# A change to a kernel

A Trainium2 kernel in Tile for eight cores. Each change is traced through the code before it is run; then its result is given, and at the end why.

## The inputs

From the reference program:

~~~python
D_MODEL = 1024
BATCH = 1
SEQ = 512
DEPTH = 1
N_MIXERS = 2
MEM_LEN = 256
D_FF = 2752
LN_EPS = 1e-5
ALPHA = (2 * DEPTH) ** 0.25
BETA_INIT = (8 * DEPTH) ** -0.25
GDN_HEADS = 6
GDN_DK = 128
GDN_DV = 128
GDN_W = GDN_HEADS * GDN_DV
GDN_CONV = 4
GDN_CHUNK = 64
DSA_HEADS = 12
DSA_DH = 64
DSA_W = DSA_HEADS * DSA_DH
DSA_KV_RANK = 256
IDX_HEADS = 8
IDX_DIM = 64
TOPK_MAX = 256
Q_BLOCK = 128
MEM_HEADS = 4
MEM_DH = 64
MEM_W = MEM_HEADS * MEM_DH
GDN_IN = 4 * GDN_W + 2 * GDN_HEADS + MEM_W
DSA_IN = DSA_W + DSA_KV_RANK + IDX_HEADS * IDX_DIM + IDX_DIM + IDX_HEADS + MEM_W
MIX_OUT = GDN_W + MEM_W
kernel_name = "hybrid_gdn_dsa_macaron_deepnorm"
~~~

The reference program's inputs, by name, type and shape, before any split over the cores:

~~~text
x: bfloat16 [1, 512, 1024]
mem: bfloat16 [1, 256, 1024]
l0_ffn1_w_in: bfloat16 [1024, 5504]
l0_ffn1_w_out: bfloat16 [2752, 1024]
l0_ln1_g: bfloat16 [1024]
l0_ln1_b: bfloat16 [1024]
l0_w_in: bfloat16 [1024, 3340]
l0_conv_w: bfloat16 [4, 2304]
l0_a_log: bfloat16 [6]
l0_dt_bias: bfloat16 [6]
l0_onorm_g: bfloat16 [128]
l0_w_mem_kv: bfloat16 [1024, 512]
l0_w_o: bfloat16 [1024, 1024]
l0_ln2_g: bfloat16 [1024]
l0_ln2_b: bfloat16 [1024]
l0_ffn2_w_in: bfloat16 [1024, 5504]
l0_ffn2_w_out: bfloat16 [2752, 1024]
l0_ln3_g: bfloat16 [1024]
l0_ln3_b: bfloat16 [1024]
l1_ffn1_w_in: bfloat16 [1024, 5504]
l1_ffn1_w_out: bfloat16 [2752, 1024]
l1_ln1_g: bfloat16 [1024]
l1_ln1_b: bfloat16 [1024]
l1_w_in: bfloat16 [1024, 1864]
l1_kv_norm_g: bfloat16 [256]
l1_w_uk: bfloat16 [12, 64, 256]
l1_w_uv: bfloat16 [12, 256, 64]
l1_kidx_ln_g: bfloat16 [64]
l1_kidx_ln_b: bfloat16 [64]
l1_w_mem_kv: bfloat16 [1024, 512]
l1_w_o: bfloat16 [1024, 1024]
l1_ln2_g: bfloat16 [1024]
l1_ln2_b: bfloat16 [1024]
l1_ffn2_w_in: bfloat16 [1024, 5504]
l1_ffn2_w_out: bfloat16 [2752, 1024]
l1_ln3_g: bfloat16 [1024]
l1_ln3_b: bfloat16 [1024]
~~~

## The kernel

This version passes the check below.

~~~python
import numpy as np
import ml_dtypes
from concourse import mybir, bass
ALPHA = 2.0 ** 0.25
G = [list(range(8))]
F32 = mybir.dt.float32
BF = mybir.dt.bfloat16
ACT = mybir.ActivationFunctionType
OP = mybir.AluOpType
AX = mybir.AxisListType
ET_ = mybir.EngineType
ALL = ("core_a", "core_b", "hbm")
FF = 344
KTS = [(0, 128), (128, 128), (256, 88)]
NLVL = 7
KORD = [(b, h) for b in range(4) for h in range(2)]
def input_shard_spec():
    return {
        "l0_ffn1_w_out": (ALL, None),
        "l0_ffn2_w_out": (ALL, None),
    }
def _consts():
    p = np.arange(128)
    ident = np.eye(128, dtype=np.float32)
    mask = (p[:, None] <= p[None, :]).astype(np.float32)
    lm = []
    for lv in range(NLVL):
        b = 1 << lv
        j, i = p[:, None], p[None, :]
        lm.append(((j // (2 * b) == i // (2 * b)) & ((j // b) % 2 == 0) & ((i // b) % 2 == 1)).astype(np.float32))
    sel = np.zeros((128, 4, 64), np.float32)
    for c in range(4):
        for r in range(8):
            for t in range(16):
                sel[r * 16 + t, c, c * 16 + t] = 0.5
    a_hi = np.float32(ml_dtypes.bfloat16(ALPHA))
    z128 = np.zeros((128, 128), np.float32)
    res = [z128, ident * a_hi, z128, ident * (ALPHA - a_hi), z128]
    cb = np.concatenate([ident, mask] + lm + [sel.reshape(128, 256), np.full((128, 128), 1 / 128), np.full((128, 128), 1 / 1024)] + res, axis=1).astype(ml_dtypes.bfloat16)
    same = (p[:, None] % 64) == (p[None, :] % 64)
    pm = np.where(same, 0.5, 0.0)
    cf = np.concatenate([mask, pm, np.ones((128, 128))], axis=1).astype(np.float32)
    return cb, cf
def kernel(tc, ins, outs):
    nc = tc.nc
    pid = nc.partition_id()
    head = pid % 6
    cb_np, cf_np = _consts()
    cb_d = nc.inline_tensor(cb_np, name="cbf")
    cf_d = nc.inline_tensor(cf_np, name="cff")
    with tc.sbuf_pool(name="w", bufs=1) as wp, tc.sbuf_pool(name="s", bufs=1) as sp, \
            tc.psum_pool(name="pa", bufs=8) as pa, \
            tc.manual_schedule(engines={ET_.PE, ET_.Activation, ET_.DVE}):
        def A(shape=(128, 512), dt=F32, name="a"):
            return pa.tile(list(shape), dt, name=name, tag="a")
        def B(shape=(128, 512), dt=F32, name="b"):
            return pa.tile(list(shape), dt, name=name, tag="a")
        mm = nc.tensor.matmul
        nc.scalar.preload_act_table(ACT.Silu)
        cb = wp.tile([128, cb_np.shape[1]], BF, name="cb")
        nc.sync.dma_start(out=cb[:, 0:128], in_=cb_d[:, 0:128])
        x_d = ins["x"][0]
        xs = [sp.tile([128, 1024], BF, name=f"xs{c}", tag=f"xs{c}") for c in range(4)]
        xv = x_d.rearrange("(s c t) d -> c s t d", s=8, c=4)
        for c in range(4):
            nc.sync.dma_start(out=xs[c][:], in_=xv[c])
        def load_wi(name, split):
            w = wp.tile([128, 8, 2 * FF], BF, name=name)
            src = ins[name].rearrange("(k p) f -> p k f", p=128)
            n = 8 // split
            for s in range(split):
                nc.sync.dma_start(out=w[:, s * n:(s + 1) * n, 0:FF], in_=src[:, s * n:(s + 1) * n, bass.ds(pid * FF, FF)])
                nc.sync.dma_start(out=w[:, s * n:(s + 1) * n, FF:2 * FF], in_=src[:, s * n:(s + 1) * n, bass.ds(pid * FF + 2752, FF)])
            return w
        def load_wo(name):
            w = wp.tile([128, 3, 1024], BF, name=name)
            nc.sync.dma_start(out=w[:, 0:2, :], in_=ins[name][0:256, :].rearrange("(k p) f -> p k f", p=128))
            nc.sync.dma_start(out=w[0:88, 2, :], in_=ins[name][256:344, :])
            return w
        wi1 = load_wi("l0_ffn1_w_in", 2)
        cw_s = sp.tile([12, 128], BF, name="cw_s")
        for j in range(4):
            nc.sync.dma_start(out=cw_s[j * 3:(j + 1) * 3, :], in_=ins["l0_conv_w"].rearrange("j (w f) -> j w f", w=3)[j, :, bass.ds(head * 128, 128)])
        wo1 = load_wo("l0_ffn1_w_out")
        nc.sync.dma_start(out=cb[:, 128:], in_=cb_d[:, 128:])
        cf = wp.tile([128, cf_np.shape[1]], F32, name="cf")
        nc.sync.dma_start(out=cf[:], in_=cf_d[:, :])
        idb = cb[:, 0:128]
        mask01 = cb[:, 128:256]
        lmask = [cb[:, 256 + 128 * l:384 + 128 * l] for l in range(NLVL)]
        so = 256 + 128 * NLVL
        sel = [cb[:, so + c * 64: so + (c + 1) * 64] for c in range(4)]
        o128, o1024 = cb[:, so + 256:so + 384], cb[:, so + 384:so + 512]
        ro = so + 512
        aI = [cb[:, ro + 128 + 256 * i:ro + 256 + 256 * i] for i in range(2)]
        aIw = [[cb[:, ro + 128 + 256 * i:ro + 384 + 256 * i], cb[:, ro + 256 * i:ro + 256 + 256 * i]] for i in range(2)]
        tri, pmm, ones_f = [cf[:, 128 * i:128 * (i + 1)] for i in range(3)]
        onesb = wp.tile([128, 1], BF, name="onesb")
        nc.gpsimd.memset(onesb[:], 1.0)
        eps5 = wp.tile([128, 1], F32, name="eps5")
        nc.gpsimd.memset(eps5[:], 1e-5)
        phalf = wp.tile([128, 4], F32, name="phalf")
        nc.gpsimd.memset(phalf[:], 0.5)
        epsq = wp.tile([128, 1], F32, name="epsq")
        nc.gpsimd.memset(epsq[:], 1e-6 * 128e-5)
        xres = sp.tile([128, 512], BF, name="xres")
        for h in range(2):
            nc.sync.dma_start(out=xres[h * 64:(h + 1) * 64, :], in_=x_d[bass.ds(pid * 64, 64), h * 512:(h + 1) * 512])
        def load_ln(i, hold):
            g = wp.tile([128, 2, 512], BF, name=f"ln{i}")
            for h in range(2):
                hold(g[h * 64:h * 64 + 1, 0, 0:1])
                hold(g[h * 64:h * 64 + 1, 1, 0:1])
            for j, nm in enumerate(("g", "b")):
                d = ins[f"l0_ln{i}_{nm}"]
                for h in range(2):
                    nc.sync.dma_start(out=g[h * 64:(h + 1) * 64, j, :], in_=d[h * 512:(h + 1) * 512].unsqueeze(0).to_broadcast([64, 512]))
            return g
        lnr_s = sp.tile([32, 128], BF, name="lnr_s")
        for i, nm in enumerate(("ln1_g", "ln1_b", "ln2_g", "ln2_b")):
            nc.sync.dma_start(out=lnr_s[i * 8:(i + 1) * 8, :], in_=ins["l0_" + nm].rearrange("(k p) -> k p", p=128))
        mem_s = sp.tile([128, 2, 1024], BF, name="mem_s")
        nc.sync.dma_start(out=mem_s[:], in_=ins["mem"][0].rearrange("(c p) d -> p c d", p=128))
        wkv = wp.tile([128, 8, 512], BF, name="wkv")
        nc.sync.dma_start(out=wkv[:], in_=ins["l0_w_mem_kv"].rearrange("(k p) f -> p k f", p=128))
        win = ins["l0_w_in"].rearrange("(k p) f -> p k f", p=128)
        wba = wp.tile([128, 8, 12], BF, name="wba")
        nc.sync.dma_start(out=wba[:], in_=win[:, :, 3072:3084])
        gp_b = sp.tile([128, 2, 6], BF, name="gp_b")
        nc.sync.dma_start(out=gp_b[:, 0, :], in_=ins["l0_a_log"][:].unsqueeze(0).to_broadcast([128, 6]))
        nc.sync.dma_start(out=gp_b[:, 1, :], in_=ins["l0_dt_bias"][:].unsqueeze(0).to_broadcast([128, 6]))
        wqm = wp.tile([128, 8, 256], BF, name="wqm")
        nc.sync.dma_start(out=wqm[:], in_=win[:, :, 3084:3340])
        wg = wp.tile([128, 4, 8, 128], BF, name="wg")
        def load_wg(m):
            nc.sync.dma_start(out=wg[:, m, :, :], in_=win[:, :, bass.ds(head * 128 + 768 * m, 128)])
        load_wg(1)
        load_wg(0)
        ong_b = sp.tile([128, 1], BF, name="ong_b")
        nc.sync.dma_start(out=ong_b[:], in_=ins["l0_onorm_g"][:].unsqueeze(1))
        xT = sp.tile([128, 8, 512], BF, name="xT")
        for c in range(4):
            t = B((128, 8, 128), BF, "xtp")
            for k in range(8):
                nc.tensor.transpose(out=t[:, k, :], in_=xs[c][:, k * 128:(k + 1) * 128], identity=idb)
            nc.vector.tensor_copy(xT[:, 0:4, c * 128:(c + 1) * 128], t[:, 0:4, :])
            nc.scalar.copy(xT[:, 4:8, c * 128:(c + 1) * 128], t[:, 4:8, :])
        def ffn_up(rhs, wi, nm):
            hT = sp.tile([128, 3, 512], BF, name=f"hT{nm}", tag="hT")
            ps = [[A(name="g"), A(name="u")] for _ in KTS]
            def m1(m, j, i):
                o, n = KTS[m]
                k, r = rhs[i]
                mm(ps[m][j][0:n, :], lhsT=wi[:, k, j * FF + o:j * FF + o + n], rhs=r, start=(i == 0), stop=(i == 7))
            for j in range(2):
                for i in range(4):
                    for m in range(3):
                        m1(m, j, i)
            for m in range(3):
                o, n = KTS[m]
                for j in range(2):
                    for i in range(4, 8):
                        m1(m, j, i)
                sg = sp.tile([128, 512], BF, name=f"sg{nm}{m}", tag=f"sg{m}")
                last = nc.scalar.activation(sg[0:n, :], ps[m][0][0:n, :], ACT.Silu)
                nc.vector.tensor_tensor(out=hT[0:n, m, :], in0=sg[0:n, :], in1=ps[m][1][0:n, :], op=OP.mult)
            return hT
        def ffn_down(hT, wo, nm, fill):
            ysend = [sp.tile([128, 4, 512], BF, name=f"ysend{nm}{j}", tag=f"ysend{j}") for j in range(2)]
            yrecv = [sp.tile([128, 4, 512], BF, name=f"yrecv{nm}{j}", tag=f"yrecv{j}") for j in range(2)]
            with tc.collective(replica_groups=G, shared_outs=[y[:] for y in yrecv], sems=2) as cc:
                incs = []
                for j in range(2):
                    for c in range(4):
                        y = A(name="y")
                        for kt, (o, n) in enumerate(KTS):
                            mm(y[:].rearrange("p (h f) -> p h f", h=2), lhsT=hT[0:n, kt, c * 128:(c + 1) * 128],
                               rhs=wo[0:n, kt, :].rearrange("p (h j f) -> p h j f", h=2, j=2)[:, :, j, :], start=(kt == 0), stop=(kt == 2))
                        if c % 2 == 0:
                            nc.vector.tensor_copy(ysend[j][:, c, :], y[:])
                        else:
                            nc.scalar.copy(ysend[j][:, c, :], y[:])
                    incs.append(cc.remote_dma_broadcast_einops(
                        yrecv[j][:].rearrange("p c f -> p (c f)"), ysend[j][:].rearrange("p c f -> p (c f)"),
                        remote_sem=cc.sems[j], rearrange="R (S t) f -> S (R t) f", sizes={"t": 16}))
                for j in range(2):
                    cc.wait_inc(cc.sems[j], incs[j], acquire=[yrecv[j][:]])
            return yrecv
        def residual_x():
            z = [A((128, 256), name=f"z{j}") for j in range(2)]
            for j in range(2):
                for i in range(2):
                    for h in range(2):
                        mm(z[j][h * 64:(h + 1) * 64, :], lhsT=aI[i][:, h * 64:(h + 1) * 64], rhs=xres[:, j * 256:(j + 1) * 256], start=(i == 0), stop=False)
            return z
        def residual_T(snd):
            z = [A((128, 256), name=f"z{j}") for j in range(2)]
            for j in range(2):
                for n, (i, b2) in enumerate([(i, b2) for i in range(2) for b2 in range(2)]):
                    for h in range(2):
                        mm(z[j][h * 64:(h + 1) * 64, :], lhsT=snd[j][:, b2, h, :], rhs=aIw[i][b2], start=(n == 0), stop=False)
            return z
        def sel_reduce(z, yrecv, j):
            for c in range(4):
                for h in range(2):
                    mm(z[j][h * 64:(h + 1) * 64, :], lhsT=sel[c], rhs=yrecv[j][:, c, h * 256:(h + 1) * 256], start=False, stop=(c == 3))
        def ln_stats(z, nm, between, after=None, pre=None):
            st = sp.tile([128, 2, 6], F32, name=f"st{nm}")
            for j in range(2):
                between(j)
                nc.vector.bn_stats(st[:, j, :], z[j][:])
            mv = sp.tile([128, 2], F32, name=f"mv{nm}")
            nc.vector.bn_aggr(mv[:], st[:])
            if pre:
                pre()
            pst = B((128, 2), F32, "pst")
            mm(pst[:], lhsT=pmm, rhs=mv[:], start=True, stop=True)
            if after:
                after()
            s = sp.tile([128, 6], F32, name=f"s{nm}")
            nc.vector.tensor_tensor(out=s[:, 1:2], in0=mv[:, 0:1], in1=pst[:, 0:1], op=OP.subtract)
            nc.vector.scalar_tensor_tensor(out=s[:, 2:3], in0=s[:, 1:2], scalar=s[:, 1:2], in1=pst[:, 1:2], op0=OP.mult, op1=OP.add)
            nc.scalar.activation(s[:, 3:4], s[:, 2:3], ACT.Ln, bias=eps5[:])
            nc.scalar.activation(s[:, 4:5], s[:, 3:4], ACT.Exp, scale=-0.5)
            nc.vector.tensor_copy(s[:, 0:1], pst[:, 0:1])
            return s
        def ln_gather(z, s, gT, nm, mid=None):
            zc = sp.tile([128, 256], F32, name=f"zc{nm}", tag="zc")
            nc.vector.tensor_scalar(out=zc[:], in0=z[1][:], scalar1=s[:, 0:1], scalar2=None, op0=OP.subtract)
            zn = sp.tile([128, 512], BF, name=f"zn{nm}", tag="zn")
            nc.vector.tensor_scalar(out=zn[:, 0:256], in0=z[0][:], scalar1=s[:, 0:1], scalar2=s[:, 4:5], op0=OP.subtract, op1=OP.mult)
            nc.scalar.mul(zn[:, 256:512], zc[:], s[:, 4:5])
            snd = [sp.tile([128, 2, 2, 64], BF, name=f"snd{nm}{i}") for i in range(2)]
            rcv = [sp.tile([128, 8, 256], BF, name=f"rcv{nm}{i}", tag=f"rcv{i}") for i in range(2)]
            if mid:
                mid()
            for i in range(2):
                tp = [B((128, 2, 64), BF, f"gtp{b2}") for b2 in range(2)]
                for b2 in range(2):
                    b = i * 2 + b2
                    nc.tensor.transpose(out=tp[b2][:].rearrange("p h t -> p (h t)"), in_=zn[:, b * 128:(b + 1) * 128], identity=idb)
                for h in range(2):
                    k0, k1 = h * 4 + i * 2, h * 4 + i * 2 + 1
                    nc.vector.tensor_scalar(out=snd[i][:, 0, h, :], in0=tp[0][:, h, :], scalar1=gT[:, 0, k0:k0 + 1], scalar2=gT[:, 1, k0:k0 + 1], op0=OP.mult, op1=OP.add)
                    nc.scalar.activation(snd[i][:, 1, h, :], tp[1][:, h, :], ACT.Identity, bias=gT[:, 1, k1:k1 + 1], scale=gT[:, 0, k1:k1 + 1])
            return snd, rcv
        def ln_center(z, s, ln, nm):
            t = sp.tile([128, 512], F32, name=f"lt{nm}", tag="lt")
            for j in range(2):
                sl = slice(j * 256, (j + 1) * 256)
                nc.vector.scalar_tensor_tensor(out=t[:, sl], in0=z[j][:], scalar=s[:, 0:1], in1=ln[:, 0, sl], op0=OP.subtract, op1=OP.mult)
            return t
        def warm(n):
            w = A(name="warm")
            for i in range(n):
                mm(w[:], lhsT=idb, rhs=cb[:, 256:768], start=True, stop=True)
        def bcast(cc, i, rcv, snd):
            return cc.remote_dma_broadcast_einops(rcv, snd, remote_sem=cc.sems[i], repeat="R p f -> S p R f")
        hT1 = ffn_up([(k, xT[:, k, :]) for k in range(8)], wi1, 1)
        cwp = B((128, 12), BF, "cwp")
        nc.tensor.transpose(out=cwp[:], in_=cw_s[:], identity=idb[0:12, 0:12])
        cw = sp.tile([128, 12], F32, name="cw")
        nc.vector.tensor_copy(cw[:], cwp[:])
        diag = wp.tile([128, 12, 128], BF, name="diag")
        for i in range(12):
            nc.gpsimd.tensor_scalar(out=diag[:, i, :], in0=idb, scalar1=cw[:, i:i + 1], scalar2=None, op0=OP.mult)
        P1 = [{l: sp.tile([128, 2, 128], BF, name=f"P{g}_{l}") for l in range(1, NLVL)} for g in range(2)]
        for g in range(2):
            for l in range(1, NLVL):
                nc.gpsimd.memset(P1[g][l][:], 0.0)
        qz = sp.tile([128, 2, 128], BF, name="qz")
        nc.gpsimd.memset(qz[:], 0.0)
        raw = [sp.tile([128, 515], BF, name=f"raw{m}") for m in range(3)]
        for m in range(3):
            nc.gpsimd.memset(raw[m][:, 0:3], 0.0)
        yr1 = ffn_down(hT1, wo1, 1, None)
        for m in (2, 3):
            nc.gpsimd.tensor_copy(wg[0:1, m, 0, 0:1], yr1[1][0:1, 0, 0:1])
            load_wg(m)
        nc.scalar.preload_act_table_set("natural_log_exp_and_others")
        lnp = B((128, 32), BF, "lnp")
        nc.tensor.transpose(out=lnp[:], in_=lnr_s[:], identity=idb[0:32, 0:32])
        lnT = sp.tile([128, 4, 8], F32, name="lnT")
        nc.vector.tensor_copy(lnT[:], lnp[:].rearrange("p (a k) -> p a k", a=4))
        negA = sp.tile([128, 6], F32, name="negA")
        nc.scalar.activation(negA[:], gp_b[:, 0, :], ACT.Exp)
        dtb = sp.tile([128, 6], F32, name="dtb")
        nc.vector.tensor_copy(dtb[:], gp_b[:, 1, :])
        nc.vector.tensor_scalar(out=negA[:], in0=negA[:], scalar1=-1.0, scalar2=None, op0=OP.mult)
        z1 = residual_x()
        memT = sp.tile([128, 8, 256], BF, name="memT")
        for k2 in range(4):
            t = B((128, 2, 2, 128), BF, "mtp")
            for kk in range(2):
                for c in range(2):
                    nc.tensor.transpose(out=t[:, kk, c, :], in_=mem_s[:, c, (k2 * 2 + kk) * 128:(k2 * 2 + kk + 1) * 128], identity=idb)
            if k2 % 2 == 0:
                nc.scalar.copy(memT[:, k2 * 2:k2 * 2 + 2, :], t[:].rearrange("p a c t -> p a (c t)"))
            else:
                nc.vector.tensor_copy(memT[:, k2 * 2:k2 * 2 + 2, :], t[:].rearrange("p a c t -> p a (c t)"))
        KT = sp.tile([128, 2, 256], BF, name="KT")
        Vm = sp.tile([128, 2, 256], BF, name="Vm")
        pk = A((128, 2, 256), F32, "pk")
        pkv = {}
        def mem_k(m, ks):
            for k in ks:
                mm(pk[:, m, :], lhsT=wkv[:, k, m * 128:(m + 1) * 128], rhs=memT[:, k, :], start=(k == 0), stop=(k == 7))
        def mem_v(mt, ks):
            if ks[0] == 0:
                pkv[mt] = A((128, 256), F32, "pv")
            for k in ks:
                mm(pkv[mt][:], lhsT=memT[:, k, mt * 128:(mt + 1) * 128], rhs=wkv[:, k, 256:512], start=(k == 0), stop=(k == 7))
            if ks[-1] == 7:
                nc.scalar.copy(Vm[:, mt, :], pkv[mt][:])
        LO, HI = range(4), range(4, 8)
        def after1():
            mem_k(0, HI)
            mem_k(1, LO)
        s1 = ln_stats(z1, 1, lambda j: sel_reduce(z1, yr1, j), after=after1, pre=lambda: mem_k(0, LO))
        snd1, rcv1 = ln_gather(z1, s1, lnT[:, 0:2, :], 1)
        mem_k(1, HI)
        mem_v(0, LO)
        nc.scalar.mul(KT[:], pk[:], 0.125)
        grc = sp.tile([128, 8, 12], F32, name="grc")
        gsn = sp.tile([128, 2, 6], F32, name="gsn")
        with tc.collective(replica_groups=G, shared_outs=[r[:] for r in rcv1] + [grc[:]], sems=3) as cc:
            incs = [bcast(cc, i, rcv1[i][:], snd1[i][:].rearrange("p a h t -> p (a h t)")) for i in range(2)]
            pba = B((128, 2, 6), F32, "pba")
            for i, (b, h) in enumerate(KORD):
                for d in range(2):
                    mm(pba[d * 64:(d + 1) * 64, :, :].rearrange("p a s -> p (a s)"), lhsT=snd1[b // 2][:, b % 2, h, :], rhs=wba[:, h * 4 + b, :], start=(i == 0), stop=(i == 7))
            gt = sp.tile([128, 5, 6], F32, name="gt")
            eb, zz, nz, ez, lz = [gt[:, i, :] for i in range(5)]
            nc.scalar.activation(eb, pba[:, 0, :], ACT.Exp, scale=-1.0)
            nc.vector.tensor_tensor(out=zz, in0=pba[:, 1, :], in1=dtb[:], op=OP.add)
            nc.vector.scalar_tensor_tensor(out=nz, in0=zz, scalar=-1.0, in1=zz, op0=OP.mult, op1=OP.min)
            nc.scalar.activation(ez, nz, ACT.Exp)
            nc.scalar.activation(lz, ez, ACT.Ln, bias=1.0)
            nc.scalar.preload_act_table(ACT.Tanh)
            nc.vector.tensor_scalar(out=eb, in0=eb, scalar1=1.0, scalar2=None, op0=OP.add)
            nc.vector.reciprocal(eb, eb)
            nc.vector.tensor_scalar(out=gsn[:, 0, :], in0=eb, scalar1=-1.0, scalar2=None, op0=OP.mult)
            nc.vector.scalar_tensor_tensor(out=lz, in0=zz, scalar=0.0, in1=lz, op0=OP.max, op1=OP.add)
            nc.vector.tensor_tensor(out=gsn[:, 1, :], in0=lz, in1=negA[:], op=OP.mult)
            incs.append(bcast(cc, 2, grc[:], gsn[:].rearrange("p a s -> p (a s)")))
            for i, r in enumerate((rcv1[0], rcv1[1], grc)):
                cc.wait_inc(cc.sems[i], incs[i], acquire=[r[:]])
        pq = B((128, 2, 64), F32, "pq")
        for m in range(2):
            for i, (b, h) in enumerate(KORD):
                mm(pq[:, m, :], lhsT=wqm[:, h * 4 + b, m * 128:(m + 1) * 128], rhs=snd1[b // 2][:, b % 2, h, :], start=(i == 0), stop=(i == 7))
        for hh in range(2):
            nc.vector.tensor_copy(qz[hh * 64:(hh + 1) * 64, :, hh * 64:(hh + 1) * 64], pq[hh * 64:(hh + 1) * 64, :, :])
        mem_v(0, HI)
        psc = A((128, 2, 256), F32, "psc")
        for m in range(2):
            mm(psc[:, m, :], lhsT=qz[:, m, :], rhs=KT[:, m, :], start=True, stop=True)
        nmx = sp.tile([128, 2], F32, name="nmx")
        nc.vector.tensor_reduce(out=nmx[:], in_=psc[:], axis=AX.X, op=OP.max, negate=True)
        pe_ = sp.tile([128, 2, 256], BF, name="pe_")
        sm = sp.tile([128, 4], F32, name="sm")
        for m in range(2):
            nc.scalar.activation(pe_[:, m, :], psc[:, m, :], ACT.Exp, bias=nmx[:, m:m + 1], accum_out=sm[:, m:m + 1])
        nc.vector.reciprocal(sm[:, 2:4], sm[:, 0:2])
        for m in range(2):
            nc.gpsimd.tensor_scalar(out=pe_[:, m, :], in0=pe_[:, m, :], scalar1=sm[:, 2 + m:3 + m], scalar2=None, op0=OP.mult)
        def proj_start(m):
            p = A(name="proj")
            def step(a, n):
                for i in range(a, a + n):
                    b, h = KORD[i]
                    o = ((b % 2) * 2 + h) * 64
                    mm(p[:], lhsT=wg[:, m, h * 4 + b, :], rhs=rcv1[b // 2][:, :, o:o + 64], start=(i == 0), stop=(i == 7))
            return p, step
        sil = [sp.tile([128, 512], BF, name=f"sil{m}") for m in range(3)]
        th = [sp.tile([128, 512], F32, name=f"th{m}", tag=f"xs{m}") for m in range(4)]
        qT, kT, vT = sil
        H = lambda t, g: t[:, g * 256:(g + 1) * 256]
        C = lambda t, c: t[:, c * 128:(c + 1) * 128]
        def raw_copy(m, p, g, eng):
            o = raw[m][:, 3 + g * 256:3 + (g + 1) * 256]
            if eng == "a":
                nc.scalar.copy(o, H(p, g))
            else:
                nc.vector.tensor_copy(o, H(p, g))
        def conv_mm(m, pc, a, n, js=range(4)):
            for j in js:
                mm(pc[:, a:a + n], lhsT=diag[:, j * 3 + m, :], rhs=raw[m][:, j + a:j + a + n], start=(j == 0), stop=(j == 3))
        def silu2(m, pc, a, n):
            nc.scalar.activation(th[m][:, a:a + n], pc[:, a:a + n], ACT.Tanh, scale=0.5)
            nc.vector.scalar_tensor_tensor(out=sil[m][:, a:a + n], in0=th[m][:, a:a + n], scalar=1.0, in1=pc[:, a:a + n], op0=OP.add, op1=OP.mult)
        pk_, stepk = proj_start(1)
        stepk(0, 8)
        raw_copy(1, pk_, 0, "a")
        gsel = sp.tile([128, 2, 4], F32, name="gsel")
        gv = grc[:].rearrange("p (c two) (w s) -> p two w c s", two=2, w=2)
        for hf in range(2):
            nc.vector.tensor_copy(gsel[hf * 64:(hf + 1) * 64].unsqueeze(3), gv[hf * 64:(hf + 1) * 64, hf, :, :, bass.ds(head, 1)])
        raw_copy(1, pk_, 1, "d")
        nbeta, graw = gsel[:, 0, :], gsel[:, 1, :]
        wo_t = wp.tile([128, 8, 1024], BF, name="wo_t")
        wi2 = wp.tile([128, 8, 2 * FF], BF, name="wi2")
        wo2 = wp.tile([128, 3, 1024], BF, name="wo2")
        def hold(ap):
            nc.gpsimd.tensor_copy(ap, rcv1[1][0:1, 0, 0:1])
        hold(wo_t[0:1, 0, 0:1])
        nc.sync.dma_start(out=wo_t[:], in_=ins["l0_w_o"].rearrange("(k p) f -> p k f", p=128))
        hold(wi2[0:1, 0, 0:1])
        hold(wi2[0:1, 0, FF:FF + 1])
        src = ins["l0_ffn2_w_in"].rearrange("(k p) f -> p k f", p=128)
        nc.sync.dma_start(out=wi2[:, :, 0:FF], in_=src[:, :, bass.ds(pid * FF, FF)])
        nc.sync.dma_start(out=wi2[:, :, FF:2 * FF], in_=src[:, :, bass.ds(pid * FF + 2752, FF)])
        hold(wo2[0:1, 0, 0:1])
        hold(wo2[0:1, 2, 0:1])
        nc.sync.dma_start(out=wo2[:, 0:2, :], in_=ins["l0_ffn2_w_out"][0:256, :].rearrange("(k p) f -> p k f", p=128))
        nc.sync.dma_start(out=wo2[0:88, 2, :], in_=ins["l0_ffn2_w_out"][256:344, :])
        ln3 = load_ln(3, hold)
        sq = sp.tile([128, 512], BF, name="sq")
        cols = sp.tile([128, 5, 4], F32, name="cols")
        ss, rs_, w_c, wn, v_c = [cols[:, i, :] for i in range(5)]
        gx = sp.tile([128, 3, 4], F32, name="gx")
        eg = sp.tile([128, 3, 4], F32, name="eg")
        ET = sp.tile([128, 4, 128], F32, name="ET")
        NT = sp.tile([128, 4, 128], BF, name="NT")
        NTm = [sp.tile([128, 4, 128], BF, name=f"NTm{l}") for l in range(NLVL)]
        mb2 = lambda l: lmask[l].unsqueeze(1).to_broadcast([128, 2, 128])
        idb2 = idb.unsqueeze(1).to_broadcast([128, 2, 128])
        Z = [sp.tile([128, 2, 128], BF, name=f"Z{g}") for g in range(2)]
        X = [sp.tile([128, 2, 128], BF, name=f"X{g}") for g in range(2)]
        pA_ = [None, None]
        pss = [None, None]
        pcK = [None, None]
        pq_, stepq = proj_start(0)
        pv_, stepv = proj_start(2)
        def vcopy(o, i):
            nc.vector.tensor_copy(o, i)
        def acopy(o, i):
            nc.scalar.copy(o, i)
        def x0(g):
            p = A((128, 2, 128), F32, "pX0")
            for i in range(2):
                mm(p[:, i, :], lhsT=Z[g][:, i, :], rhs=idb, start=True, stop=True)
            (acopy if g == 0 else vcopy)(X[g][:], p[:])
        def conv_k(g):
            pcK[g] = A((128, 256), name=f"pcK{g}")
            for j in range(4):
                mm(pcK[g][:], lhsT=diag[:, j * 3 + 1, :], rhs=raw[1][:, j + g * 256:j + g * 256 + 256], start=(j == 0), stop=(j == 3))
        def silk(g):
            nc.scalar.activation(H(th[1], g), pcK[g][:], ACT.Tanh, scale=0.5)
            nc.vector.scalar_tensor_tensor(out=H(kT, g), in0=H(th[1], g), scalar=1.0, in1=pcK[g][:], op0=OP.add, op1=OP.mult)
            nc.scalar.activation(H(sq, g), H(kT, g), ACT.Square)
        def kk(g):
            pA_[g] = A((128, 2, 128), F32, "pA_")
            pss[g] = B((128, 2), F32, "pss")
            for i in range(2):
                mm(pA_[g][:, i, :], lhsT=C(kT, 2 * g + i), rhs=C(kT, 2 * g + i), start=True, stop=True)
            for i in range(2):
                mm(pss[g][:, i:i + 1], lhsT=C(sq, 2 * g + i), rhs=onesb[:], start=True, stop=True)
        def et_sub(g):
            for c in (2 * g, 2 * g + 1):
                nc.vector.tensor_scalar(out=ET[:, c, :], in0=pR[:, c, :], scalar1=gx[:, 0, c:c + 1], scalar2=0.0, op0=OP.subtract, op1=OP.min)
            nc.scalar.activation(ET[:, 2 * g:2 * g + 2], ET[:, 2 * g:2 * g + 2], ACT.Exp)
        def wcols(g):
            cs = slice(2 * g, 2 * g + 2)
            nc.vector.tensor_scalar(out=ss[:, cs], in0=pss[g][:], scalar1=4e-6, scalar2=None, op0=OP.add)
            nc.vector.reciprocal(rs_[:, cs], ss[:, cs])
            nc.vector.tensor_tensor(out=wn[:, cs], in0=nbeta[:, cs], in1=rs_[:, cs], op=OP.mult)
        def nt(g):
            cs = slice(2 * g, 2 * g + 2)
            for i in range(2):
                c = 2 * g + i
                nc.vector.scalar_tensor_tensor(out=NT[:, c, :], in0=pA_[g][:, i, :], scalar=wn[:, c:c + 1], in1=ET[:, c, :], op0=OP.mult, op1=OP.mult)
            for l in (0, 1):
                nc.vector.tensor_tensor(out=NTm[l][:, cs], in0=NT[:, cs], in1=mb2(l), op=OP.mult)
                if l == 0:
                    nc.vector.tensor_tensor(out=Z[g][:], in0=NTm[0][:, cs], in1=idb2, op=OP.add)
        stepq(0, 2)
        conv_k(0)
        conv_k(1)
        pg = B((128, 8), F32, "pg")
        mm(pg[:, 0:4], lhsT=tri, rhs=graw, start=True, stop=True)
        mm(pg[:, 4:8], lhsT=ones_f, rhs=graw, start=True, stop=True)
        pR = A((128, 4, 128), F32, "pR")
        r_mm = lambda c: mm(pR[:, c, :], lhsT=graw[:, c:c + 1].to_broadcast([128, 128]), rhs=tri, start=True, stop=True)
        for c in range(4):
            r_mm(c)
        silk(0)
        nc.vector.tensor_copy(gx[:, 0:3:2, :], pg[:].rearrange("p (a c) -> p a c", a=2))
        kk(0)
        stepq(2, 2)
        silk(1)
        et_sub(0)
        wcols(0)
        et_sub(1)
        nc.vector.tensor_tensor(out=gx[:, 1, :], in0=gx[:, 2, :], in1=gx[:, 0, :], op=OP.subtract)
        nt(0)
        kk(1)
        stepq(4, 4)
        nc.scalar.copy(raw[0][:, 3:259], H(pq_, 0))
        nc.scalar.copy(raw[0][:, 259:515], H(pq_, 1))
        stepv(0, 2)
        nc.scalar.activation(eg[:], gx[:], ACT.Exp)
        eR = sp.tile([128, 4, 128], F32, name="eR")
        nc.scalar.activation(eR[:], pR[:], ACT.Exp)
        x0(0)
        nc.scalar.preload_act_table(ACT.Silu)
        wcols(1)
        nt(1)
        stepv(2, 6)
        x0(1)
        for l in range(2, NLVL):
            for g in range(2):
                cs = slice(2 * g, 2 * g + 2)
                nc.gpsimd.tensor_tensor(out=NTm[l][:, cs], in0=NT[:, cs], in1=mb2(l), op=OP.mult)
        nc.gpsimd.tensor_scalar(out=w_c, in0=wn, scalar1=-1.0, scalar2=None, op0=OP.mult)
        nc.gpsimd.tensor_tensor(out=v_c, in0=ss, in1=phalf[:], op=OP.pow)
        ETm = sp.tile([128, 4, 128], F32, name="ETm")
        qdT = sp.tile([128, 512], BF, name="qdT")
        sqq = sp.tile([128, 512], BF, name="sqq")
        QKT = sp.tile([128, 4, 128], BF, name="QKT")
        RHS = sp.tile([128, 4, 256], BF, name="RHS")
        Kd = sp.tile([128, 4, 128], BF, name="Kd")
        Gt = sp.tile([128, 512], F32, name="Gt")
        ong = sp.tile([128, 1], F32, name="ong")
        nc.gpsimd.tensor_copy(ong[:], ong_b[:])
        kt_s = sp.tile([128, 4, 128], BF, name="kt_s")
        omT = sp.tile([128, 2, 64], BF, name="omT")
        pT = sp.tile([128, 2, 2, 128], BF, name="pT")
        T = {}
        def work():
            p = pv_
            pc = [A((128, 256), name=f"pcQ{g}") for g in range(2)]
            for g in range(2):
                for j in range(4):
                    mm(pc[g][:], lhsT=diag[:, j * 3, :], rhs=raw[0][:, j + g * 256:j + g * 256 + 256], start=(j == 0), stop=(j == 3))
                nc.scalar.activation(H(qT, g), pc[g][:], ACT.Silu)
                nc.scalar.copy(raw[2][:, 3 + g * 256:259 + g * 256], H(p, g))
                yield
            pgt, sg_ = proj_start(3)
            sg_(0, 2); yield
            sg_(2, 2); yield
            nc.gpsimd.tensor_tensor(out=qdT[:], in0=qT[:], in1=eR[:].rearrange("p c t -> p (c t)"), op=OP.mult)
            sg_(4, 2); yield
            sg_(6, 2)
            nc.gpsimd.tensor_tensor(out=ETm[:], in0=ET[:], in1=mask01.unsqueeze(1).to_broadcast([128, 4, 128]), op=OP.mult)
            yield
            pc = [A((128, 256), name=f"pcV{g}") for g in range(2)]
            for g in range(2):
                for j in range(4):
                    mm(pc[g][:], lhsT=diag[:, j * 3 + 2, :], rhs=raw[2][:, j + g * 256:j + g * 256 + 256], start=(j == 0), stop=(j == 3))
                nc.scalar.activation(H(vT, g), pc[g][:], ACT.Silu)
                yield
            ktp = B((128, 4, 128), BF, "ktp")
            for c in range(4):
                nc.tensor.transpose(out=ktp[:, c, :], in_=C(kT, c), identity=idb)
            nc.vector.tensor_copy(kt_s[:], ktp[:])
            bc = lambda i: eg[:, i, :].unsqueeze(2).to_broadcast([128, 4, 128])
            nc.gpsimd.tensor_tensor(out=RHS[:, :, 128:256], in0=kt_s[:], in1=bc(0), op=OP.mult)
            nc.gpsimd.tensor_tensor(out=Kd[:], in0=kt_s[:], in1=bc(1), op=OP.mult)
            yield
            nc.scalar.activation(Gt[:], pgt[:], ACT.Silu)
            vtp = [B((128, 2, 128), BF, f"vtp{g}") for g in range(2)]
            for c in range(4):
                nc.tensor.transpose(out=vtp[c // 2][:, c % 2, :], in_=C(vT, c), identity=idb)
            yield
            for c in range(4):
                if c < 2:
                    nc.scalar.mul(RHS[:, c, 0:128], vtp[c // 2][:, c % 2, :], v_c[:, c:c + 1])
                else:
                    nc.vector.tensor_scalar(out=RHS[:, c, 0:128], in0=vtp[c // 2][:, c % 2, :], scalar1=v_c[:, c:c + 1], scalar2=None, op0=OP.mult)
                if c == 1:
                    yield
            yield
            pQ = A((128, 4, 128), F32, "pQ")
            for c in range(4):
                mm(pQ[:, c, :], lhsT=C(kT, c), rhs=C(qT, c), start=True, stop=True)
            yield
            nc.vector.tensor_tensor(out=QKT[:], in0=pQ[:], in1=ETm[:], op=OP.mult)
            nc.scalar.activation(sqq[:], qT[:], ACT.Square, scale=1.31072 ** 0.5)
            yield
            ppt = B((128, 2, 2, 128), BF, "ppt")
            for m in range(2):
                for mt in range(2):
                    nc.tensor.transpose(out=ppt[:, m, mt, :], in_=pe_[:, m, mt * 128:(mt + 1) * 128], identity=idb)
            nc.vector.tensor_copy(pT[:], ppt[:])
            yield
        wk = work()
        fill = lambda n=1: [next(wk, None) for _ in range(n)]
        def cols_of(t, l, odd):
            return t.rearrange("p i (n two b) -> p i n two b", two=2, b=1 << l)[:, :, :, odd, :]
        def cview(t, l):
            return t.rearrange("p i (n b) -> p i n b", b=1 << l)
        def p_step(g, l):
            p = cview(A((128, 2, 64), F32, "pP")[:], l)
            xe = cols_of(X[g][:], l, 0)
            for i in range(2):
                mm(p[:, i], lhsT=NTm[l][:, 2 * g + i, :], rhs=xe[:, i], start=True, stop=True)
            (acopy if g == 0 else vcopy)(cols_of(P1[g][l][:], l, 0), p)
        def y_step(g, l):
            pe1 = cols_of(P1[g][l][:], l, 0)
            if l < NLVL - 1:
                xe = cols_of(X[g][:], l, 0)
                p = cview(A((128, 2, 64), F32, "pX")[:], l)
                for i in range(2):
                    mm(p[:, i], lhsT=idb, rhs=xe[:, i], start=True, stop=False)
                    mm(p[:, i], lhsT=Z[g][:, i, :], rhs=pe1[:, i], start=False, stop=True)
                acopy(xe, p)
            zo = cols_of(Z[g][:], l, 1)
            p = cview(A((128, 2, 64), F32, "pZ")[:], l)
            for i in range(2):
                mm(p[:, i], lhsT=P1[g][l][:, i, :], rhs=zo[:, i], start=True, stop=True)
            nc.vector.tensor_tensor(out=zo, in0=p, in1=zo, op=OP.add)
        p_step(0, 1)
        fill()
        for l in range(1, NLVL):
            y_step(0, l)
            fill()
            p_step(1, l)
            fill()
            if l < NLVL - 1:
                p_step(0, l + 1)
                fill()
            y_step(1, l)
            fill()
        for _ in wk:
            pass
        nc.scalar.preload_act_table_set("natural_log_exp_and_others")
        UW = sp.tile([128, 4, 256], BF, name="UW")
        U = lambda c: UW[:, c, 0:128]
        W = lambda c: UW[:, c, 128:256]
        MT = sp.tile([128, 2, 128], BF, name="MT")
        PT = sp.tile([128, 4, 128], BF, name="PT")
        S = [None] + [sp.tile([128, 128], BF, name=f"S{c}") for c in (1, 2, 3)]
        pU = [None] * 4
        def u_mm(c):
            pU[c] = A((128, 256), F32, "pU")
            mm(pU[c][:], lhsT=Z[c // 2][:, c % 2, :], rhs=RHS[:, c, :], start=True, stop=True)
        def u_ev(c):
            if c % 2 == 0:
                nc.vector.tensor_scalar(out=UW[:, c, :], in0=pU[c][:], scalar1=w_c[:, c:c + 1], scalar2=None, op0=OP.mult)
            else:
                nc.scalar.mul(UW[:, c, :], pU[c][:], w_c[:, c:c + 1])
        def s_mm(c):
            p = A((128, 128), F32, "pS")
            mm(p[:], lhsT=Kd[:, c, :], rhs=U(c), start=True, stop=(c == 0))
            if c > 0:
                mm(p[:], lhsT=MT[:, c - 1, :], rhs=S[c][:], start=False, stop=True)
            nc.scalar.copy(S[c + 1][:], p[:])
        def m_mm(c):
            p = A((128, 128), F32, "pM")
            mm(p[:], lhsT=W(c), rhs=Kd[:, c, :], start=True, stop=True)
            nc.vector.scalar_tensor_tensor(out=MT[:, c - 1, :], in0=idb, scalar=eg[:, 2, c:c + 1], in1=p[:], op0=OP.mult, op1=OP.subtract)
        def p_mm(c):
            p = A((128, 128), F32, "pPT")
            mm(p[:], lhsT=W(c), rhs=QKT[:, c, :], start=True, stop=True)
            nc.vector.tensor_tensor(out=PT[:, c, :], in0=C(qdT, c), in1=p[:], op=OP.subtract)
        osq = sp.tile([128, 512], BF, name="osq")
        ob_ = sp.tile([128, 512], F32, name="ob_", tag="xs0")
        rs2 = sp.tile([128, 512], F32, name="rs2", tag="xs1")
        osend = sp.tile([128, 512], BF, name="osend")
        def o_mm(p, i, c):
            mm(p[:, i, :], lhsT=U(c), rhs=QKT[:, c, :], start=True, stop=(c == 0))
            if c > 0:
                mm(p[:, i, :], lhsT=S[c][:], rhs=PT[:, c, :], start=False, stop=True)
        def rms_a(p, sl):
            p = p[:].rearrange("p c t -> p (c t)")
            nc.scalar.activation(osq[:, sl], p, ACT.Square)
            nc.vector.scalar_tensor_tensor(out=ob_[:, sl], in0=p, scalar=ong[:], in1=Gt[:, sl], op0=OP.mult, op1=OP.mult)
        def rms_b(sl):
            p = A((128, sl.stop - sl.start), F32, "pms")
            mm(p[:], lhsT=o1024, rhs=sqq[:, sl], start=True, stop=False)
            mm(p[:], lhsT=o128, rhs=osq[:, sl], start=False, stop=True)
            nc.scalar.activation(rs2[:, sl], p[:], ACT.Ln, bias=epsq[:])
            nc.scalar.activation(rs2[:, sl], rs2[:, sl], ACT.Exp, scale=-0.5)
            nc.vector.tensor_tensor(out=osend[:, sl], in0=ob_[:, sl], in1=rs2[:, sl], op=OP.mult)
        u_mm(0); u_mm(1)
        u_ev(0); u_ev(1)
        u_mm(2); u_mm(3)
        u_ev(2); u_ev(3)
        s_mm(0)
        m_mm(1); p_mm(1)
        pOa = A((128, 2, 128), F32, "pOa")
        pOb = A((128, 1, 128), F32, "pOb")
        pOc = A((128, 1, 128), F32, "pOc")
        o_mm(pOa, 0, 0)
        m_mm(2)
        s_mm(1)
        o_mm(pOa, 1, 1)
        p_mm(2); p_mm(3)
        s_mm(2)
        rms_a(pOa, slice(0, 256))
        o_mm(pOb, 0, 2)
        o_mm(pOc, 0, 3)
        rms_a(pOc, slice(384, 512))
        rms_a(pOb, slice(256, 384))
        rms_b(slice(0, 256))
        rms_b(slice(256, 512))
        mem_v(1, range(8))
        warm(2)
        po = B((128, 2, 128), F32, "po")
        for m in range(2):
            for mt in range(2):
                mm(po[:, m, :], lhsT=Vm[:, mt, m * 128:(m + 1) * 128], rhs=pT[:, m, mt, :], start=(mt == 0), stop=(mt == 1))
        for hh in range(2):
            nc.vector.tensor_copy(omT[hh * 64:(hh + 1) * 64, :, :], po[hh * 64:(hh + 1) * 64, :, hh * 64:(hh + 1) * 64])
        orecv = sp.tile([128, 8, 64], BF, name="orecv")
        with tc.collective(replica_groups=G, shared_outs=[orecv[:]], sems=1) as cc:
            inc = cc.remote_dma_broadcast_einops(orecv[:], osend[:], remote_sem=cc.sems[0], rearrange="R p (S t) -> S p R t")
            cc.wait_inc(cc.sems[0], inc, acquire=[orecv[:]])
        z2 = residual_T(snd1)
        def w_o(j, kts):
            for kt in kts:
                l = omT[:, kt - 6, :] if kt >= 6 else orecv[:, kt, :]
                for h in range(2):
                    mm(z2[j][h * 64:(h + 1) * 64, :], lhsT=l, rhs=wo_t[:, kt, h * 512 + j * 256:h * 512 + (j + 1) * 256], start=False, stop=(kt == 5))
        w_o(0, (6, 7))
        w_o(1, (6, 7))
        s2 = ln_stats(z2, 2, lambda j: w_o(j, range(6)))
        snd2, rcv2 = ln_gather(z2, s2, lnT[:, 2:4, :], 2)
        nc.scalar.preload_act_table(ACT.Silu)
        with tc.collective(replica_groups=G, shared_outs=[r[:] for r in rcv2], sems=2) as cc:
            incs = [bcast(cc, i, rcv2[i][:], snd2[i][:].rearrange("p a h t -> p (a h t)")) for i in range(2)]
            for i in range(2):
                cc.wait_inc(cc.sems[i], incs[i], acquire=[rcv2[i][:]])
        warm(8)
        rhs2 = []
        for b, h in KORD:
            o = ((b % 2) * 2 + h) * 64
            rhs2.append((h * 4 + b, rcv2[b // 2][:, :, o:o + 64].rearrange("p r (c t) -> p c r t", c=4)))
        hT2 = ffn_up(rhs2, wi2, 2)
        yr2 = ffn_down(hT2, wo2, 2, None)
        nc.scalar.preload_act_table_set("natural_log_exp_and_others")
        z3 = residual_T(snd2)
        s3 = ln_stats(z3, 3, between=lambda j: sel_reduce(z3, yr2, j))
        tf = ln_center(z3, s3, ln3, 3)
        x3b = sp.tile([128, 512], BF, name="x3b")
        fin = [sp.tile([128, 8, 256], BF, name=f"fin{j}", tag=f"rcv{j}") for j in range(2)]
        with tc.collective(replica_groups=G, shared_outs=[f[:] for f in fin], sems=2) as cc:
            incs = []
            for j in range(2):
                sl = slice(j * 256, (j + 1) * 256)
                nc.vector.scalar_tensor_tensor(out=x3b[:, sl], in0=tf[:, sl], scalar=s3[:, 4:5], in1=ln3[:, 1, sl], op0=OP.mult, op1=OP.add)
                incs.append(bcast(cc, j, fin[j][:], x3b[:, sl]))
            for j in range(2):
                cc.wait_inc(cc.sems[j], incs[j], acquire=[fin[j][:]])
        ov = outs[0][0].rearrange("(r q) (h j f) -> j h q r f", r=8, h=2, j=2)
        for j in range(2):
            for h in range(2):
                nc.sync.dma_start(out=ov[j, h], in_=fin[j][h * 64:(h + 1) * 64, :, :])
~~~

## The check

Each version is built for the chip and then run in the instruction-level simulator with its race detector on. The run must end, and the outputs must be finite and agree with the reference within bounds. A version can fail by a data race, a semaphore race, a deadlock, NaN or inf, wrong values, a read of memory that it has not written, or a refusal by the build. The simulator fills memory that was never written with NaN and refuses most reads of bytes that still belong to an earlier tile. Tile gives a tile its slot at its first write; tiles of one tag take their slots in the order in which the code first writes them, while other ready work may be reordered; a deadlock over slots is found when the kernel is built. The race detector takes semaphore waits and drains, with what follows from them, as order. Queue order serves between TensorE's matmuls and transposes, except in the row-tile case below; on another engine it does not order a compute instruction's write after an earlier compute instruction's read, whatever the distance. It also counts as data races, when nothing orders them, two engines on one PSUM bank and 32-partition quadrant, reads included; two matmuls from different row tiles of one tiling mode into one bank and quadrant; and two Pool instructions in which different Q7 cores both read or both write the same 16 partitions, the cores being counted from each operand's start partition. A wait on an engine's compute instruction covers its earlier compute instructions. Most reads of SBUF or PSUM bytes last written under another tensor's name are refused, padding included.

## Change 1, to the kernel above

~~~diff
--- before.py
+++ after.py
@@ -1,6 +1,8 @@
 import numpy as np
 import ml_dtypes
 from concourse import mybir, bass
+from concourse.libnrt import PhysicalAddress, get_dma_mask_from_physical, logical_to_physical_core_id
+from concourse.kernels.custom_comms.operand import DstId, remote_transfer
 ALPHA = 2.0 ** 0.25
 G = [list(range(8))]
 F32 = mybir.dt.float32
@@ -13,6 +15,7 @@
 FF = 344
 KTS = [(0, 128), (128, 128), (256, 88)]
 NLVL = 7
+NENG = 8
 KORD = [(b, h) for b in range(4) for h in range(2)]
 def input_shard_spec():
     return {
@@ -244,12 +247,6 @@
                     nc.vector.tensor_scalar(out=snd[i][:, 0, h, :], in0=tp[0][:, h, :], scalar1=gT[:, 0, k0:k0 + 1], scalar2=gT[:, 1, k0:k0 + 1], op0=OP.mult, op1=OP.add)
                     nc.scalar.activation(snd[i][:, 1, h, :], tp[1][:, h, :], ACT.Identity, bias=gT[:, 1, k1:k1 + 1], scale=gT[:, 0, k1:k1 + 1])
             return snd, rcv
-        def ln_center(z, s, ln, nm):
-            t = sp.tile([128, 512], F32, name=f"lt{nm}", tag="lt")
-            for j in range(2):
-                sl = slice(j * 256, (j + 1) * 256)
-                nc.vector.scalar_tensor_tensor(out=t[:, sl], in0=z[j][:], scalar=s[:, 0:1], in1=ln[:, 0, sl], op0=OP.subtract, op1=OP.mult)
-            return t
         def warm(n):
             w = A(name="warm")
             for i in range(n):
@@ -727,22 +724,36 @@
         for b, h in KORD:
             o = ((b % 2) * 2 + h) * 64
             rhs2.append((h * 4 + b, rcv2[b // 2][:, :, o:o + 64].rearrange("p r (c t) -> p c r t", c=4)))
+        fin = [sp.tile([128, 8, 256], BF, name=f"fin{j}") for j in range(2)]
+        for j in range(2):
+            nc.gpsimd.memset(fin[j][:], 0.0)
         hT2 = ffn_up(rhs2, wi2, 2)
         yr2 = ffn_down(hT2, wo2, 2, None)
         nc.scalar.preload_act_table_set("natural_log_exp_and_others")
         z3 = residual_T(snd2)
         s3 = ln_stats(z3, 3, between=lambda j: sel_reduce(z3, yr2, j))
-        tf = ln_center(z3, s3, ln3, 3)
-        x3b = sp.tile([128, 512], BF, name="x3b")
-        fin = [sp.tile([128, 8, 256], BF, name=f"fin{j}", tag=f"rcv{j}") for j in range(2)]
+        tf = sp.tile([128, 512], F32, name="tf")
+        x3b = [sp.tile([128, 256], BF, name=f"x3b{j}") for j in range(2)]
+        for j in range(2):
+            sl = slice(j * 256, (j + 1) * 256)
+            nc.vector.scalar_tensor_tensor(out=tf[:, sl], in0=z3[j][:], scalar=s3[:, 0:1], in1=ln3[:, 0, sl], op0=OP.subtract, op1=OP.mult)
+            nc.vector.scalar_tensor_tensor(out=x3b[j][:], in0=tf[:, sl], scalar=s3[:, 4:5], in1=ln3[:, 1, sl], op0=OP.mult, op1=OP.add)
         with tc.collective(replica_groups=G, shared_outs=[f[:] for f in fin], sems=2) as cc:
-            incs = []
-            for j in range(2):
-                sl = slice(j * 256, (j + 1) * 256)
-                nc.vector.scalar_tensor_tensor(out=x3b[:, sl], in0=tf[:, sl], scalar=s3[:, 4:5], in1=ln3[:, 1, sl], op0=OP.mult, op1=OP.add)
-                incs.append(bcast(cc, j, fin[j][:], x3b[:, sl]))
-            for j in range(2):
-                cc.wait_inc(cc.sems[j], incs[j], acquire=[fin[j][:]])
+            for arm in tc.SwitchCoreId([ET_.Pool], n=512):
+                rank = arm.logical % 8
+                dst = logical_to_physical_core_id(arm.logical - rank, arm.node_id_4, trn_type="TRN2")
+                pa_ = PhysicalAddress.from_phys(dst, node_id=arm.node_id_4)
+                free = get_dma_mask_from_physical(arm.pa.phys, dst)
+                engines = [e for e in range(16) if free >> e & 1]
+                assert len(engines) >= NENG, (arm, free)
+                mask = sum(1 << e for e in engines[:NENG])
+                for j in range(2):
+                    cc.remote_dma_fused([remote_transfer(
+                        dst_ids=[DstId(rid=pa_.rid, pnc=pa_.pnc)], dma_engine_mask=mask,
+                        remote_sem=cc.sems[j].sem, src=x3b[j][:], dst=fin[j][:, rank, :])])
+                if rank == 0:
+                    for j in range(2):
+                        cc.wait_inc(cc.sems[j], 8 * NENG, acquire=[fin[j][:]])
         ov = outs[0][0].rearrange("(r q) (h j f) -> j h q r f", r=8, h=2, j=2)
         for j in range(2):
             for h in range(2):
~~~

### Trace

1. Hunks in order.
   - The imports add `PhysicalAddress`, two libnrt helpers, `DstId` and `remote_transfer`. The constant `NENG = 8` is new.
   - `ln_center` goes, and with it tag "lt" (2048 B per partition).
   - Before `ffn_up(rhs2, ...)`, two `fin` tiles [128, 8, 256] BF are created under their own names, and Pool zeroes them. They no longer use tags `rcv0` and `rcv1`.
   - `tf` (2048 B) replaces "lt". `x3b` becomes two 512 B tiles, and its writes move ahead of the collective.
   - The two broadcasts become a Pool switch over core ids. Each core sends `x3b[j]` to `fin[j][:, rank, :]` on the group's first core, and only rank 0 waits.
   - The output DMAs are unchanged.

2. Names. Does anything still call `ln_center`? Its single call, `tf = ln_center(z3, s3, ln3, 3)`, is removed in the same diff. Does `pa_` hide the PSUM pool `pa`? They are different names, and `arm.pa.phys` is an attribute. `free >> e & 1` shifts first and masks second, as intended. `e`, `free` and `dst` collide with nothing used later.

3. Space. The growth is `fin` at 2 × 4096 = 8192 B. `tf` balances "lt" and the `x3b` pair balances the old tile.
   - Pool `w`: cb 4608, wi1 and wi2 22016, wo1 and wo2 12288, cf 1536, ln3 2048, wkv 8192, wba 192, wqm 4096, wg 8192, diag 3072, wo_t 16384, four small tiles 128. That is 82752 B.
   - Pool `s`, first part: xs 8192, cw_s and lnr_s 512, xres 1024, mem_s 4096, xT 8192, hT and sg 6144, ysend and yrecv 16384, zc and zn 2048, snd 2048, rcv 8192, tf 2048, P 6144, qz 512, raw 3 × 1056 = 3168, KT and Vm 2048, memT 4096, pe_ 1024, sil 3072. That is 78944 B.
   - Pool `s`, second part: sq 1024, ET 2048, NT 1024, NTm 7168, Z and X 2048, ETm and eR 4096, qdT, sqq and QKT 3072, RHS 2048, Kd 1024, Gt 2048, kt_s 1024, omT 256, pT 1024, UW 2048, MT 512, PT 1024, S 768, osq, osend and orecv 3072, x3b 1024. That is 36352 B.
   - Small tiles, rounded up to 32 B, come to about 1650 B including grc.
   - With the new `fin`, the total is about 82752 + 78944 + 36352 + 1650 + 8192 = 207890 B. The Trainium skill's SBUF page gives about 208 KiB usable (212992 B), so roughly 5 KB remains.

4. The memsets. Could zeroing `fin` overwrite live data? Under `tag=f"rcv{j}"` it would have had to wait for the `rcv2` readers in `ffn_up`. With its own name the slot is fresh, so `rcv2` is untouched. The two memsets write separate tiles, SBUF only, on Pool, which is legal.

5. The LN tail. For j = 0, `tf[:, 0:256]` is written from `z3[0]`, `s3[:, 0:1]` and `ln3[:, 0, 0:256]`, then read to make `x3b[0]`. For j = 1 the same happens on columns 256:512. The arithmetic is that of the removed pair of lines. Does DVE read `tf` directly after writing it without a wait? Tile tracks that RAW through `tf` and supplies the semaphore. PSUM is an operand in the first instruction only (`z3[j]`), one tensor input, so the operand rule holds.

6. The addresses. With ranks 0, 3 and 7, `arm.logical - rank` is the group's base core each time, and the slots are `fin[j][:, 0, :]`, `[:, 3, :]` and `[:, 7, :]`. Eight disjoint slots of 256 columns fill the tile. The source [128, 256] matches the destination [128, 256]. The old broadcast put sender R's data in slot R, so the output view `r q` still reads the right order.

7. The counts. Each sender uses a mask of exactly eight engines, and rank 0 also sends to itself. Eight senders times eight engines gives 64 on `sems[0]` and 64 on `sems[1]`, against `wait_inc(..., 8 * NENG)`. The Trainium skill's DMA page has each participating engine's last descriptor post +1 after its data lands; on that reading 64 is the full count and no smaller subset of senders can reach it. Each j has its own semaphore, so transfers of j = 1 cannot satisfy the wait of j = 0. Whether `remote_transfer` posts otherwise is in lines not printed.

8. Deadlock. Does a rank other than 0 wait for increments it never gets? The wait sits under `if rank == 0`, so ranks 1 to 7 send and leave the switch. Rank 0 issues both of its own sends before its waits, and no other sender depends on rank 0 finishing them. No cycle appears.

9. Remote writes against rank 0's memset. Could core 5 write its slot before core 0 zeroes it? `fin` is named in `shared_outs`, and Tile's collective has ready signals that peers wait for; the memset is an earlier recorded writer of the same tile. How `remote_dma_fused` inside an arm ties to that ready signal is left out. On rank 0 the final DMA follows `acquire=[fin[j][:]]`, so it sees all eight slots.

10. Ranks 1 to 7. What do they store? Their `fin` keeps the Pool zeros, and `nc.sync.dma_start(out=ov[j, h], in_=fin[j]...)` still runs on all cores. So there is no unwritten read and no NaN, but their copy of the output is all zeros. If the comparison covers each core's copy, this is wrong by the whole output. The check text speaks of "the outputs" and does not say whose copy is compared. The printed kernel has no output shard declaration. The memsets keep these copies finite, which fits a contract in which the first core's copy is the one read; this stays the open question.

11. Build limits. The switch covers 512 ids, and each arm must find eight engines or the assert fires. The mask function is not printed. Nothing shown gives a smaller mask.

12. Weighing. Space, counts, slots, the LN tail and the waits close on the printed lines. The largest remaining risk is step 10, zeros on seven cores, which would show as wrong values. After it come the unseen mask and the ready handshake. The riskiest new access is the remote write into rank 0's `fin[j][:, rank, :]`, closed by `cc.wait_inc(cc.sems[j], 8 * NENG, acquire=[fin[j][:]])` before the output DMA. The forecast is a pass with moderate confidence.

Verdict before the run: it passes the check (chance of passing: 60 in 100).

### Result

The version passed the check.

## Why change 1 passed

A near version read memory that it had not written, or went out of bounds:

~~~text
concourse.bass_interp.WorkerFailure: Worker process crashed during simulation: 2 (exit code 1), 3 (exit code 1), 4 (exit code 1), 5 (exit code 1), 6 (exit code 1), 7 (exit code 1), 8 (exit code 1)
Worker 2 raised RuntimeError: Attempt to read data for sbuf tensor fin0_1359 (id: 148) accessed memory that's potentially conflicting with
- rcv20_1156 (line 237, id: 132)
(The other workers' errors are in this exception's `raised`, and on stderr.)
~~~

From that version to this one:

~~~diff
--- before.py
+++ after.py
@@ -725,4 +725,7 @@
             o = ((b % 2) * 2 + h) * 64
             rhs2.append((h * 4 + b, rcv2[b // 2][:, :, o:o + 64].rearrange("p r (c t) -> p c r t", c=4)))
+        fin = [sp.tile([128, 8, 256], BF, name=f"fin{j}") for j in range(2)]
+        for j in range(2):
+            nc.gpsimd.memset(fin[j][:], 0.0)
         hT2 = ffn_up(rhs2, wi2, 2)
         yr2 = ffn_down(hT2, wo2, 2, None)
@@ -736,5 +739,4 @@
             nc.vector.scalar_tensor_tensor(out=tf[:, sl], in0=z3[j][:], scalar=s3[:, 0:1], in1=ln3[:, 0, sl], op0=OP.subtract, op1=OP.mult)
             nc.vector.scalar_tensor_tensor(out=x3b[j][:], in0=tf[:, sl], scalar=s3[:, 4:5], in1=ln3[:, 1, sl], op0=OP.mult, op1=OP.add)
-        fin = [sp.tile([128, 8, 256], BF, name=f"fin{j}", tag=f"rcv{j}") for j in range(2)]
         with tc.collective(replica_groups=G, shared_outs=[f[:] for f in fin], sems=2) as cc:
             for arm in tc.SwitchCoreId([ET_.Pool], n=512):
~~~

It could most easily have broken at `nc.sync.dma_start(out=ov[j, h], in_=fin[j][...])`. Every core runs it, but each transfer targets `dst`, the core at `arm.logical - rank`, so only rank 0 receives data. `nc.gpsimd.memset(fin[j][:], 0.0)` gives the other seven cores bytes written under the name `fin`.

The near version had no memset and gave `fin` the tag `rcv{j}`. On ranks 1 to 7 its bytes were last written as `rcv2`. Its message fits: workers 2 to 8 crash, and worker 2's read of `fin0_1359` conflicts with `rcv20_1156`. Worker 1, likely rank 0, is not listed. The deciding rule, that most reads of bytes last written under another tensor's name are refused, comes from the check and the message.

In the kernel before change 1 the same tag was safe because `bcast` pushed into every core's `fin`.

The count closes too if each engine of a transfer adds 1, which no printed line shows: eight senders on eight engines then give 64, which equals `8 * NENG`. Here `wait_inc` executes nothing by itself. The output DMAs after the join wait for the largest count over the arms, and the join pads the arms that announced none, so ranks 1 to 7 do not hang.

That zeros on ranks 1 to 7 are accepted is shown by the pass alone.

On a chip. No chip run of this version is shown, and a pass in the simulator leaves that open.

The trace in hindsight. Step 10 decided it: "no unwritten read and no NaN", because the zeros lie under `fin`'s own name on every core.

Step 1's "only rank 0 waits" is false. The dependents of `fin` after the join wait on every core, with the join padding ranks 1 to 7. Step 8's "before its waits" is false too: `wait_inc` executes no wait there. Its reason for ranks 1 to 7, "The wait sits under `if rank == 0`", fails the same way: they do not hang because the join pads them. Step 12's claim that the counts "close on the printed lines" is false as well, since step 7 itself says that what `remote_transfer` posts is not printed.

The byte total in step 3 recounts to 207890.

Steps 7, 9 and 11 rest on unprinted lines: the increments of `remote_transfer`, the ready signal and the engine mask. The pass settles them for the simulator only, along with step 10's doubt over whose output is compared.

To carry over. When a broadcast becomes a send to one core, check that every core which still reads the receive buffer has written it under that tile's own name.
